# A change to a kernel

A Trainium2 kernel in raw Bass. Each change is traced through the code before it is run; then its result is given, and at the end why.

## The inputs

From the reference program:

~~~python
D_MODEL = 1024
BATCH = 1
SEQ = 256
DEPTH = 1
DEC_BATCH = 8
DEC_SEQ = 8
PAST_LEN = 2048
PAGE_SIZE = 128
MIX_WIDTH = D_MODEL
POOL_WIDTH = MIX_WIDTH // 2
GMLP_WIDTH = MIX_WIDTH - POOL_WIDTH
POOL_WINDOWS = (2, 4, 8, 16)
N_POOL_GROUPS = len(POOL_WINDOWS)
POOL_GROUP = POOL_WIDTH // N_POOL_GROUPS
POOL_HIST = max(POOL_WINDOWS) - 1
CHUNK = 128
N_GMLP_HEADS = 4
GMLP_HEAD = GMLP_WIDTH // N_GMLP_HEADS
IN_WIDTH = POOL_WIDTH + 2 * GMLP_WIDTH
N_EXPERT_GROUPS = 4
EXPERTS_PER_GROUP = 8
N_EXPERTS = N_EXPERT_GROUPS * EXPERTS_PER_GROUP
TOP_K_INNER = 2
D_EXPERT = D_MODEL // 2
PLE_DIM = 256
EPS = 1e-6
kernel_name = 'hybrid_pool_gmlp_hmoe_decode_step'
_drawn_inputs = setup_inputs
def setup_inputs(seed: int = 0) -> dict:
    key = jax.random.key(seed)
    ks = jax.random.split(key, 32)
    f = jnp.float32
    nrm = lambda k, shape, s: jax.random.normal(k, shape, f) * s
    gain = lambda k, shape: 1.0 + 0.05 * jax.random.normal(k, shape, f)
    return {
        'x_prompt': nrm(ks[0], (BATCH, SEQ, D_MODEL), 1.0),
        'x_sample': nrm(ks[1], (DEC_BATCH, DEC_SEQ, D_MODEL), 1.0),
        'state_pool': nrm(ks[2], (DEPTH, DEC_BATCH, POOL_HIST, POOL_WIDTH), 0.5),
        'p_prompt': nrm(ks[3], (DEPTH, BATCH, SEQ, PLE_DIM), 1.0),
        'p_sample': nrm(ks[4], (DEPTH, DEC_BATCH, DEC_SEQ, PLE_DIM), 1.0),
        'g_mix': gain(ks[5], (DEPTH, D_MODEL)),
        'w_in': nrm(ks[6], (DEPTH, D_MODEL, IN_WIDTH), D_MODEL ** -0.5),
        'w_pool': nrm(ks[7], (DEPTH, N_POOL_GROUPS, POOL_GROUP, POOL_GROUP), POOL_GROUP ** -0.5),
        'pool_scale': gain(ks[8], (DEPTH, POOL_WIDTH)),
        'g_v': gain(ks[9], (DEPTH, GMLP_WIDTH)),
        'b_v': nrm(ks[10], (DEPTH, GMLP_WIDTH), 0.02),
        'w_spatial': nrm(ks[11], (DEPTH, N_GMLP_HEADS, CHUNK, CHUNK), CHUNK ** -0.5),
        'b_spatial': gain(ks[12], (DEPTH, N_GMLP_HEADS, CHUNK)),
        'w_out': nrm(ks[13], (DEPTH, MIX_WIDTH, D_MODEL), MIX_WIDTH ** -0.5),
        'g_ffn': gain(ks[14], (DEPTH, D_MODEL)),
        'w_rg': nrm(ks[15], (DEPTH, D_MODEL, N_EXPERT_GROUPS), D_MODEL ** -0.5),
        'b_rg': nrm(ks[16], (DEPTH, N_EXPERT_GROUPS), 0.01),
        'w_re': nrm(ks[17], (DEPTH, D_MODEL, N_EXPERTS), D_MODEL ** -0.5),
        'b_re': nrm(ks[18], (DEPTH, N_EXPERTS), 0.01),
        'w_eg': nrm(ks[19], (DEPTH, N_EXPERTS, D_MODEL, D_EXPERT), D_MODEL ** -0.5),
        'w_eu': nrm(ks[20], (DEPTH, N_EXPERTS, D_MODEL, D_EXPERT), D_MODEL ** -0.5),
        'w_ed': nrm(ks[21], (DEPTH, N_EXPERTS, D_EXPERT, D_MODEL), D_EXPERT ** -0.5),
        'w_ple': nrm(ks[22], (DEPTH, PLE_DIM, D_MODEL), PLE_DIM ** -0.5),
        'g_ple': gain(ks[23], (DEPTH, D_MODEL)),
        'w_ple_gate': nrm(ks[24], (DEPTH, D_MODEL, D_MODEL), D_MODEL ** -0.5),
        'g_final': gain(ks[25], (D_MODEL,)),
    }
def setup_inputs(seed=0):
    import zlib
    import numpy as np
    out = dict(_drawn_inputs(seed))
    spreads = {}
    factors = {'b_v': 2.726, 'b_rg': 4.766, 'b_re': 5.126, 'g_ple': 7.73}
    for name, (base, spread) in spreads.items():
        noise = np.random.default_rng([zlib.crc32(name.encode()), seed]).standard_normal(out[name].shape)
        drawn = base * np.exp(spread * noise) if base else spread * noise
        out[name] = __import__('jax').numpy.asarray(drawn.astype(out[name].dtype))
    for name, factor in factors.items():
        out[name] = (out[name] * factor).astype(out[name].dtype)
    return out
~~~

## The kernel

This version passes the check below. Parts that the changes do not touch are left out, as marked.

~~~python
from contextlib import ExitStack
import numpy as np
import concourse.bass as bass
from concourse import mybir
from concourse.alu_op_type import AluOpType as ALU
ACT = mybir.ActivationFunctionType
AX = mybir.AxisListType
F32 = mybir.dt.float32
F32R = mybir.dt.float32r
BF16 = mybir.dt.bfloat16
I32 = mybir.dt.int32
U32 = mybir.dt.uint32
P = 128
D = 1024
KC = D // P
SEQ, DEC_B, DEC_L = 256, 8, 8
NS = DEC_B * DEC_L
NT = SEQ + NS
TILES = 3
ROWS = [P, P, NS]
W = 512
# ... lines 22 to 26 left out
NE = 32
PLE = 256
EPS = 1e-6
BIG = 3.0e38
# ... lines 31 to 36 stand in the diff
MBLOCKS = 8
UBLOCKS = 4
SBLOCKS = 3
SPLIT = SBLOCKS * BLOCK
UNITS = 12
ROUNDS = PAIRS + 1
HI_RING, LO_RING = 4, 3
NOWHERE = 4096.0
EMPTY = 1024
def need(eng, sem, value):
    if not (isinstance(value, int) and value <= 0):
        eng.wait_ge(sem, value)
def chain(eng, sem):
    count = [0]
    def link(ins):
        count[0] += 1
        ins.then_inc(sem, 1)
        eng.wait_ge(sem, count[0])
    return link
def build(nc, x_prompt, x_sample, state_pool, p_prompt, p_sample, g_mix, w_in, w_pool, pool_scale,
# ... lines 57 to 60 left out
    with ctx:
        ctx.enter_context(nc.allow_non_contiguous_dma(reason="small transposed weights"))
        def sem(name):
            return ctx.enter_context(nc.semaphore(name))
        hn_rows = nc.dram_tensor("hn_rows", (NT, D), F32, kind="Internal").ap()
        moe_rows = nc.dram_tensor("moe_rows", (2 * NT, D), F32, kind="Internal").ap()
# ... lines 67 to 73 left out
        w_gate_v = w_ple_gate[0].rearrange("(p k) n -> p (k n)", k=KC)
        def sb(name, shape, dt=F32, stack=ctx):
            return stack.enter_context(nc.sbuf_tensor(name, shape, dt))
        ring = sb("ring", [P, RING, MBLOCKS * BLOCK])
# ... lines 78 to 84 stand in the diff
        cw = sb("cw", [P, 2, TILES])
# ... lines 86 to 94 stand in the diff
            def sa(name, shape, dt=F32):
                return sb(name, shape, dt, mixer)
            perm = sa("perm", [P, TILES, KC, P])
            nT = sa("nT", [P, KC, TILES * P])
            mixT = sa("mixT", [P, KC, NT])
            vt = sa("vt", [P, TILES, W])
            g_row = sa("g_row", [P, D])
# ... lines 102 to 110 left out
        with ExitStack() as experts:
            hi = sb("hi", [P, HI_RING, SPLIT], F32R, experts)
            lo = sb("lo", [P, LO_RING, SPLIT], F32R, experts)
            xr = sb("xr", [P, KC, 2, 2, HALF], F32R, experts)
            xz = sb("xz", [P, 2, 2, P], F32, experts)
            h32 = sb("h32", [P, 4, P], F32, experts)
# ... lines 117 to 124 stand in the diff
        gv_row, bv_row = ring[:, 5, 2 * D:2 * D + W], ring[:, 5, 2 * D + W:3 * D]
        wsp = small_w[:, 0:W].rearrange("p (h s) -> p h s", h=NG)
        hist = small_w[0:DEC_B * HIST, W:2 * W]
# ... lines 128 to 139 left out
        h_half = xg[0:NS, 0:BLOCK]
# ... lines 141 to 143 left out
        junk = win[:, :, :, :].rearrange("p a g n -> p (a g n)")[:, 0:TILES * D].rearrange(
            "p (t d) -> p t d", t=TILES)
        zp = ext[:, :, HIST:EXT_S]
# ... lines 147 to 162 stand in the diff
            a = taken[0]
            taken[0] += n
            assert taken[0] <= NG * EXT
# ... lines 166 to 168 left out
        grp, grp_x, grp_w = take_t(8), take_t(NG), take_t(NG)
        em, oh1, oh2, tmp = take_t(NE), take_t(NE), take_t(NE), take_t(NE)
        top, top_n, g_n = take_t(8), take_t(8), take_t(8)
# ... lines 172 to 177 stand in the diff
        ps = ctx.enter_context(nc.psum_tensor("ps", [P, 8, 512], F32))
        p_gu, p_t, p_y, p_x = ps[:, 0:2, :], ps[:, 2, :], ps[:, 3:5, :], ps[:, 5:7, :]
        IDX, FIRST_IDX, LOGITS, LOGIT_ROWS, PLACES = 7, 4, 6, 7, 5
        p_t = p_t[:, 0:2 * 4 * SLOTS].rearrange("p (g j s) -> p g j s", g=2, j=4)
        h_bank, hn_bank = (4, 2, 0), (6, 4, 2)
        def at_half(t, half):
            return slice(half * NS, half * NS + NS) if t == TILES - 1 else slice(0, P)
# ... lines 185 to 212 left out
        iota_s, sel_r, idx_s, rows_r, most_r = (sem(n) for n in (
# ... lines 214 to 219 left out
        y_copied, y_added, y_scat = sem("y_copied"), sem("y_added"), sem("y_scattered")
        cur_in, cur_out, x_gath = sem("gather_rows_set"), sem("scatter_rows_set"), sem("x_gathered")
# ... lines 222 to 230 left out
        def over_pass(eng, one_pass):
            one_pass(0)
            eng.wait_ge(most_r, 1)
# ... lines 234 to 249 left out
        def wait_for_buffer(eng, n, u, last, size):
            if last:
                before = u + (UNITS - 1 - u) // size * size
                eng.wait_ge(unit_done, (n - 1) * UNITS + before + 1)
            elif not (isinstance(n, int) and n * UNITS + u < size):
                eng.wait_ge(unit_done, n * UNITS + u - size + 1)
        @block.sync
        def _(sp):
# ... lines 258 to 280 left out
            def load_round(n, i, q, first, last):
                for slot in range(RING):
                    if has(2 * slot, first, last):
                        sp.wait_ge(wo_s, 3)
                        sp.wait_ge(unit_done, (n - 1) * UNITS + 2 * slot + 2)
                        kind, of_b = ((0, 0), (1, 0), (2, -1), (0, 1), (1, 1), (2, 0))[slot]
                        src = expert_w[kind][bass.ds(i * 2 + of_b, 1), :, :].rearrange("o p n -> (o p) n")
                        if last:
                            cut = UBLOCKS * BLOCK
                            sp.dma_start(ring[:, slot, 0:cut], src[:, 0:cut]).then_inc(raw_in[slot], 16)
                            sp.dma_start(ring[:, slot, cut:], src[:, cut:]).then_inc(last_in, 16)
# ... lines 292 to 302 left out
            def store_hn(t):
                sp.wait_ge(normed, 3 + t + 1)
                sp.dma_start(hn_rows[t * P:t * P + ROWS[t], :],
                             perm[0:ROWS[t], t].rearrange("p k q -> p (k q)")).then_inc(hn_out, 16)
            def first_round(n, i, q, first, last):
# ... lines 308 to 319 left out
            def one_pass(q):
                def step(n, i, q, first, last):
                    (first_round if isinstance(n, int) and n == 0 else load_round)(n, i, q, first, last)
                over_rounds(sp, q, step)
# ... lines 324 to 327 left out
            for s in range(2):
                sp.wait_ge(unit_done, UNITS * (PAIRS - 1) + 2 * (3 + s) + 2)
                sp.dma_start(ring[:, 3 + s, :], w_gate_v[:, 4 * D * s:4 * D * (s + 1)]).then_inc(gate_in, 16)
            sp.wait_ge(unit_done, UNITS * PAIRS)
# ... lines 332 to 338 stand in the diff
                                 moe_rows[c * NT + t * P:c * NT + t * P + r, :]).then_inc(moe_in[t][c], 16)
            for t, r in enumerate(ROWS):
                sp.wait_ge(y_s, t + 1)
# ... lines 342 to 347 left out
        def _(pool):
            link = chain(pool, pool_c)
            link(nc.gpsimd.memset(ident[:, :], 0.0))
            nc.gpsimd.affine_select(out=ident[:, :], in_=ident[:, :], compare_op=ALU.not_equal, fill=1.0,
                                    base=0, pattern=[[-1, P]], channel_multiplier=1).then_inc(ident_s, 1)
# ... lines 353 to 357 left out
            for base in (0, -HALF):
                link(nc.gpsimd.affine_select(out=fold[:, :], in_=fold[:, :], compare_op=ALU.not_equal,
                                             fill=1.0, base=base, pattern=[[-1, SLOTS]],
                                             channel_multiplier=1))
# ... lines 362 to 367 stand in the diff
            nc.gpsimd.memset(row_out[:, :], EMPTY).then_inc(const_s, 1)
            nc.gpsimd.memset(ones, 1.0).then_inc(const_s, 1)
            pool.wait_ge(wsp_f, 2)
            nc.gpsimd.affine_select(out=bd, in_=bd, compare_op=ALU.is_ge, fill=0.0, base=0,
                                    pattern=[[0, NG], [1, NS]], channel_multiplier=-1).then_inc(bd_ready, 1)
            pool.wait_ge(row_in_s, 16)
            nc.gpsimd.tensor_copy(
                bss.rearrange("p (h b l) -> p h b l", h=NG, b=DEC_B),
                bsp[:, :, 0:DEC_L].unsqueeze(2).to_broadcast([1, NG, DEC_B, DEC_L])).then_inc(bd_ready, 1)
            nc.gpsimd.affine_select(out=wsT[:, :, :], in_=wsT[:, :, :], compare_op=ALU.is_ge, fill=0.0,
                                    base=0, pattern=[[0, NG], [1, P]],
                                    channel_multiplier=-1).then_inc(ws_masked, 1)
# ... lines 380 to 382 left out
            link(nc.gpsimd.iota(tok_f[:, :, 0], [[0, TILES]], base=0, channel_multiplier=1,
                                allow_small_or_imprecise_dtypes=True))
            link(nc.gpsimd.iota(tok_f[:, :, 1], [[P, TILES]], base=-EMPTY, channel_multiplier=0,
                                allow_small_or_imprecise_dtypes=True))
            link(nc.gpsimd.tensor_copy(tok[:, :, 0:2], tok_f))
# ... lines 388 to 416 stand in the diff
                    pool.wait_ge(rows_r, 2 * q + 2)
                    pool.sem_inc(turns, 1)
# ... lines 419 to 426 stand in the diff
                        last = nc.gpsimd.memset(buf[:, c], 0.0)
                last.then_inc(pads, 1)
            def one_pass(q):
                if isinstance(q, int):
                    pool.wait_ge(normed, 6)
                slot_numbers()
                if isinstance(q, int):
                    pool.wait_ge(lg_s, 1)
                    zero(xr[:, :, :, :, SLOTS:HALF].bitcast(F32), xz[:, :, :, SLOTS:P],
                         h32[:, :, SLOTS:P], hr[:, :, :, SLOTS:HALF].bitcast(F32))
                pool.wait_ge(rows_r, 2 * q + 1)
# ... lines 438 to 444 stand in the diff
                pool.sem_inc(turns, 1)
            over_pass(pool, one_pass)
            nc.gpsimd.memset(spare[:, 0:1], 0.0).then_inc(scattered, 1)
        @block.tensor
        def _(pe):
            mm = nc.tensor.matmul
            def tr(out, in_):
                k = in_.shape[0]
                return nc.tensor.transpose(out, in_, ident[0:k, 0:k])
            pe.wait_ge(ident_s, 1)
            def transposes(t, r, bank, m):
                for k in range(KC):
                    last = tr(ps[:, bank + k // 4, (k % 4) * P:(k % 4) * P + m], perm[0:m, t, k, :])
# ... lines 458 to 466 left out
            for g in range(NG):
                for k in range(KC):
                    last = mm(ps[:, 4 + g, 0:NT], w_a[:, k, g * P:(g + 1) * P], nT[:, k, 0:NT],
# ... lines 470 to 520 left out
            for g in range(NG):
                mm(ps[:, 4 + g, 0:NT], wpl[:, g, :], mixT[:, g, :], start=True, stop=True).then_inc(pl_s, 1)
# ... lines 523 to 555 left out
            def logits(t, r):
                pe.wait_ge(nT_f, 3 + t + 1)
                for k in range(KC):
                    last = mm(ps[0:NG + NE, LOGITS, t * P:t * P + r], rt[:, k, :], nT[:, k, t * P:t * P + r],
# ... lines 560 to 572 left out
            for t in range(TILES):
                last = tr(ps[:, LOGIT_ROWS, t * (NG + NE):(t + 1) * (NG + NE)], lgT[:, t * P:(t + 1) * P])
            last.then_inc(lg_s, 1)
            def ple_product(n):
                t, half = n // 2, n % 2
                if n == 0:
                    pe.wait_ge(ple_in, 16)
                    pe.wait_ge(nT_f, 6)
                need(pe, ple_f, n - 1 if n > 3 else 0)
                for k in range(2):
                    done = mm(ps[0:ROWS[t], ple_bank[n], :], pT[:, k, t * P:t * P + ROWS[t]],
# ... lines 584 to 589 stand in the diff
                for c in range(t + 1):
                    mm(ps[:, PLACES, t * NE:(t + 1) * NE], before if c == t else ones_b, memb[:, c, :],
                       start=c == 0, stop=c == t)
            for c in range(TILES):
                last = mm(ps[:, PLACES, TILES * NE:(TILES + 1) * NE], ones_b, memb[:, c, :],
# ... lines 595 to 612 stand in the diff
                slot, e, down = u // 2, u // 6, u % 6 >= 4
                for b in range(UBLOCKS):
                    blk = (u % 2) * UBLOCKS + b
                    if down:
                        out, z = p_y[:, blk % 2, :], h32[:, blk // 2, :]
# ... lines 618 to 623 left out
                    cut = slice(b * BLOCK, (b + 1) * BLOCK)
                    if b < SBLOCKS:
                        mm(out, parts, hi[:, u % HI_RING, cut], start=begin, stop=False)
                        done = mm(out, parts, lo[:, u % LO_RING, cut], start=False, stop=end)
                    else:
                        done = mm(out, z, ring[:, slot, blk * BLOCK:(blk + 1) * BLOCK],
                                  start=begin, stop=end)
                done.then_inc(unit_done, counted(u, first, last))
            def turn_hidden(x):
                if isinstance(x, int) and x == 0:
                    pe.wait_ge(ple_f, 6)
                pe.wait_ge(gu_copied, 2 * x + 2)
                need(pe, hr_ready, x)
                for c in range(2):
                    for j in range(4):
                        done = mm(p_t[:, c, j, :], gu[:, c, j, :], fold[:, :], start=True, stop=True)
                done.then_inc(t_done, 1)
            def step(n, i, q, first, last):
                x = (q * PAIRS + i) * 2
                if not last:
                    pe.wait_ge(xr_ready, q * PAIRS + i + 1)
                for u in range(UNITS):
                    if not has(u, first, last):
                        continue
                    if u == 4:
                        pe.wait_ge(hr_ready, x)
                        pe.wait_ge(y_added, x - 1)
                    if u == 10:
                        turn_x(n + 1)
                        pe.wait_ge(hr_ready, x + 1)
                        need(pe, y_added, x)
# ... lines 655 to 674 stand in the diff
            def turn_rows(t, r):
                pe.wait_ge(nrm2, t + 1)
                need(pe, cp2, t)
# ... lines 678 to 680 left out
            for _ in range(2):
                mm(ps[:, 5, :], ident[:, :], w_ple_sb[:, 0, 0:BLOCK], start=True, stop=True)
            turn_rows(0, P)
            for t, r in enumerate(ROWS):
                pe.wait_ge(cp2, t + 1)
                for half, k in halves_by_chunk(t):
                    w = ring[:, 3 + k // 4, (k % 4) * D + half * BLOCK:(k % 4) * D + (half + 1) * BLOCK]
                    done = mm(ps[at_half(t, half), 2 * t + half, :], nT[:, k, t * P:t * P + r], w,
# ... lines 689 to 694 left out
        def _(act):
            acti = nc.scalar.activation
            def norm(t, r, col, s_sq, s_ms, s_rt, base):
                acti(junk[0:r, t, :], h[0:r, t, :], ACT.Square,
                     accum_out=stat[0:r, col, t:t + 1]).then_inc(s_sq, 1)
                act.wait_ge(s_ms, base + t + 1)
                acti(stat[0:r, col + 2, t:t + 1], stat[0:r, col + 1, t:t + 1], ACT.Sqrt).then_inc(s_rt, 1)
# ... lines 702 to 715 left out
            acti(wsT[:, :, :], ps[:, 3, :].rearrange("p (h t) -> p h t", h=NG), ACT.Copy).then_inc(wsp_f, 1)
            for t, r in enumerate(ROWS):
                act.wait_ge(v_s, t + 1)
                if t < TILES - 1:
                    acti(vt[0:r, t, :], ps[0:r, t, :], ACT.Gelu_apprx_tanh).then_inc(v_f, 1)
                else:
                    for half in range(2):
                        cut = slice(half * W // 2, half * W // 2 + W // 2)
# ... lines 724 to 726 left out
            acti(bd, ps[0:NS, 7, 0:NG * NS].rearrange("p (h t) -> p h t", h=NG), ACT.Copy).then_inc(wsp_f, 1)
            act.wait_ge(v_ms, 3)
            acti(stat[:, 6, :], stat[:, 5, :], ACT.Sqrt).then_inc(v_rt, 1)
            for g in range(NG):
# ... lines 731 to 733 left out
                acti(mixT[:, NG + g, :], ps[:, 3 + g, 0:NT], ACT.Gelu_apprx_tanh).then_inc(u_f, 1)
            act.wait_ge(small_in, 48)
            for g in range(NG):
                act.wait_ge(pl_s, g + 1)
                acti(mixT[:, g, :], ps[:, 4 + g, 0:NT], ACT.Copy, scale=psc[:, g:g + 1]).then_inc(pl_f, 1)
            for t, r in enumerate(ROWS):
                if t == TILES - 1:
                    act.wait_ge(wo_s, TILES)
                    acti(h_half, ps[at_half(t, 1), h_bank[t] + 1, :], ACT.Copy).then_inc(half_f, 1)
# ... lines 743 to 745 left out
            acti(grp_w[:, :, :], grp_x[:, :, :], ACT.Exp).then_inc(ge_s, 1)
            act.wait_ge(ex2_in, 1)
            acti(e_2[:, :, :], m_t[:, :, :], ACT.Exp).then_inc(e2_s, 1)
            def copy_ple(n):
                t, half = n // 2, n % 2
                act.wait_ge(ple_s, n + 1)
                acti(ple[0:ROWS[t], t, half * BLOCK:(half + 1) * BLOCK], ps[0:ROWS[t], ple_bank[n], :],
                     ACT.Copy).then_inc(ple_f, 1)
            def high_x(n):
# ... lines 755 to 768 stand in the diff
                elif last:
                    act.wait_ge(last_in, q * 16 + 16)
                wait_for_buffer(act, n, u, last, HI_RING)
                off = (u % 2) * UBLOCKS * BLOCK
                acti(hi[:, u % HI_RING, :], ring[:, u // 2, off:off + SPLIT],
                     ACT.Copy).then_inc(hi_ready, counted(u, first, last))
            def copy_gu(n, x, u):
                c = (u % 6) // 2
                act.wait_ge(unit_done, n * UNITS + u + 1)
                if c == 0:
                    need(act, t_done, x)
                acti(gu[:, c, :, :].rearrange("p j q -> p q j"),
                     p_gu[:, c, :].rearrange("p (q j) -> p q j", j=4), ACT.Copy).then_inc(gu_copied, 1)
            def silu(x):
                act.wait_ge(t_done, x + 1)
                need(act, hr_ready, x)
                acti(sg[:, :, :], p_t[:, 0], ACT.Silu).then_inc(silu_done, 1)
            def step(n, i, q, first, last):
                x = (q * PAIRS + i) * 2
                def high(*units):
                    for u in units:
                        high_w(n, i, q, u, first, last)
                if not first:
                    copy_gu(n - 1, x - 1, 9)
                if last:
                    high(4, 5)
# ... lines 795 to 816 stand in the diff
                if not (first or last):
                    high(4, 5)
                if not last:
                    copy_gu(n, x, 1)
                    high(6, 7)
# ... lines 822 to 828 stand in the diff
                    high(11)
                    copy_gu(n, x + 1, 7)
            def one_pass(q):
                over_rounds(act, q, step)
# ... lines 833 to 836 left out
            for t, r in enumerate(ROWS):
                act.wait_ge(scale2, t + 1)
                sig = (mixT[0:r, :, :].rearrange("p a b -> p (a b)") if t != 1 else win_flat[0:r, :])[:, 0:D]
                for half in range(2):
                    act.wait_ge(gt_s, 2 * t + half + 1)
                    rows_t = at_half(t, half)
                    acti(sig[:, half * BLOCK:(half + 1) * BLOCK], ps[rows_t, 2 * t + half, :], ACT.Sigmoid,
                         scale=stat[rows_t, 3, t:t + 1]).then_inc(sig_s, 1)
                acti(stat[0:1, 13, t:t + 1], stat[0:1, 14, t:t + 1], ACT.Sqrt)
                act.wait_ge(h3_s, 2 * t + 2)
                acti(ext_flat[0:r, 0:D], h[0:r, t, :], ACT.Square,
                     accum_out=stat[0:r, 8, t:t + 1]).then_inc(sq2, 1)
                act.wait_ge(ms2, 3 + t + 1)
                acti(stat[0:r, 10, t:t + 1], stat[0:r, 9, t:t + 1], ACT.Sqrt).then_inc(rt2, 1)
        @block.vector
        def _(dve):
            V = nc.vector
            link = chain(dve, vec_c)
            def mean_square(t, r, col, s_sq, s_ms, base):
                dve.wait_ge(s_sq, base + t + 1)
                V.tensor_scalar(stat[0:r, col + 1, t:t + 1], stat[0:r, col, t:t + 1], 1.0 / D, EPS,
                                ALU.mult, ALU.add).then_inc(s_ms, 1)
            def norm_rows(t, r, col, s_sq, s_ms, s_rt, base, gain, out, done):
                mean_square(t, r, col, s_sq, s_ms, base)
                dve.wait_ge(s_rt, base + t + 1)
# ... lines 862 to 886 left out
            for g in range(NG):
# ... lines 888 to 890 left out
                V.tensor_copy(zs[:, g, :, HIST:EXT_B],
                              ps[:, 4 + g, SEQ:NT].rearrange("p (b l) -> p b l", b=DEC_B)).then_inc(a_f, 1)
# ... lines 893 to 922 left out
            for t, r in enumerate(ROWS):
# ... lines 924 to 926 left out
                V.tensor_scalar(stat[0:r, 5, t:t + 1], mv[0:r, t, 1:2], EPS, None, ALU.add).then_inc(v_ms, 1)
# ... lines 928 to 930 left out
            for t, r in enumerate(ROWS):
# ... lines 932 to 934 left out
                V.tensor_tensor(vt[0:r, t, :], vt[0:r, t, :], bv_row[0:r], ALU.add).then_inc(v_n, 1)
# ... lines 936 to 947 left out
            for t, r in enumerate(ROWS):
                dve.wait_ge(wo_s, t + 1)
                if t < TILES - 1:
                    V.tensor_tensor(h[0:r, t, :].rearrange("p (b n) -> p b n", b=2),
                                    h[0:r, t, :].rearrange("p (b n) -> p b n", b=2),
                                    ps[0:r, h_bank[t]:h_bank[t] + 2, :], ALU.add).then_inc(h_s, 1)
                else:
                    V.tensor_tensor(h[0:r, t, 0:BLOCK], h[0:r, t, 0:BLOCK], ps[0:r, h_bank[t], :], ALU.add)
                    dve.wait_ge(half_f, 1)
                    V.tensor_tensor(h[0:r, t, BLOCK:D], h[0:r, t, BLOCK:D], h_half, ALU.add).then_inc(h_s, 1)
# ... lines 958 to 966 left out
            V.tensor_scalar(lgT[:, 0:NT], ps[0:NG + NE, LOGITS, 0:NT], b_col[:, :], None,
                            ALU.add).then_inc(lgT_f, 1)
# ... lines 969 to 987 left out
            link(V.tensor_tensor(pen, numbers[:, :, 0:NG], bc(g_n[:, :, 0:1], NG), ALU.is_equal))
            link(V.tensor_scalar(pen, pen, -1.0, BIG, ALU.add, ALU.mult))
            for t in range(TILES):
                last = V.tensor_tensor(groups(em)[:, t], groups(le)[:, t],
                                       pen[:, t, :].unsqueeze(2).to_broadcast([P, NG, NE // NG]), ALU.add)
            link(last)
            for t in range(TILES):
                last = V.max(out=top[:, t, :], in_=em[:, t, :])
            link(last)
            for t in range(TILES):
                last = V.max_index(top_u[:, t, :], top[:, t, :], em[:, t, :])
# ... lines 999 to 1001 left out
            V.tensor_tensor(oh1, numbers, bc(top_n[:, :, 0:1], NE), ALU.is_equal)
            link(V.tensor_tensor(oh2, numbers, bc(top_n[:, :, 1:2], NE), ALU.is_equal))
            link(V.tensor_tensor(memb, oh1, oh2, ALU.add))
            V.memset(memb[NS:P, 2, :], 0.0).then_inc(memb_s, 1)
            dve.wait_ge(memb_s, 1)
            link(V.tensor_scalar(tmp, memb, -NOWHERE, NOWHERE, ALU.mult, ALU.add))
            link(V.tensor_copy(tok[:, :, 2:3], top_n[:, :, 1:2]))
# ... lines 1009 to 1037 stand in the diff
            V.tensor_copy(most[:, :], m_1[:, 0, :]).then_inc(most_r, 1)
            dve.wait_ge(most_r, 1)
            dve.wait_ge(ge_s, 1)
            link(V.tensor_reduce(s_g, grp_w, AX.X, ALU.add))
            dve.wait_ge(e2_s, 1)
            link(V.tensor_scalar(m_1, e_2, 1.0, None, ALU.add))
            link(V.tensor_tensor(m_1, m_1, s_g, ALU.mult))
            link(V.reciprocal(cw[:, 0, :], m_1.rearrange("p t o -> p (t o)")))
            link(V.tensor_tensor(cw[:, 1, :], cw[:, 0, :], e_2.rearrange("p t o -> p (t o)"), ALU.mult))
            def low_x(x):
# ... lines 1048 to 1063 stand in the diff
                wait_for_buffer(dve, n, u, last, LO_RING)
                off = (u % 2) * UBLOCKS * BLOCK
                V.tensor_tensor(lo[:, u % LO_RING, :], ring[:, u // 2, off:off + SPLIT],
                                hi[:, u % HI_RING, :].bitcast(F32),
                                ALU.subtract).then_inc(lo_ready, counted(u, first, last))
            def hidden(x, units):
                dve.wait_ge(silu_done, x + 1)
                need(dve, unit_done, units)
# ... lines 1072 to 1077 left out
            def step(n, i, q, first, last):
                x = (q * PAIRS + i) * 2
                def low(*units):
                    for u in units:
                        low_w(n, u, first, last)
# ... lines 1083 to 1105 stand in the diff
                    low(*((5,) if last else (4, 5)))
# ... lines 1107 to 1113 stand in the diff
                    low(11)
            def one_pass(q):
                if not isinstance(q, int):
                    count = [0]
                    each = 6
                    def step_q(ins):
                        count[0] += 1
                        ins.then_inc(pass_c, 1)
                        dve.wait_ge(pass_c, (q - 1) * each + count[0])
                    step_q(V.tensor_scalar(place[:, :, :], place[:, :, :], float(-SLOTS), None, ALU.add))
                    first_slots(q, step_q)
                    steps[0] = step_q
                over_rounds(dve, q, step)
            over_pass(dve, one_pass)
            V.memset(spare[:, 1:2], 0.0).then_inc(experts_done, 1)
            dve.wait_ge(gl_in, 32)
            for t, r in enumerate(ROWS):
                for c in range(2):
                    dve.wait_ge(moe_in[t][c], 16)
                    V.scalar_tensor_tensor(out=h[0:r, t, :], in0=ring[0:r, c, t * D:(t + 1) * D],
                                           scalar=cw[0:r, c, t:t + 1], in1=h[0:r, t, :], op0=ALU.mult,
                                           op1=ALU.add).then_inc(h2_s, 1)
                    dve.wait_ge(h2_s, 2 * t + c + 1)
                V.tensor_tensor(perm[0:r, t].rearrange("p k q -> p q k"),
                                h[0:r, t, :].rearrange("p (q k) -> p q k", k=KC),
                                ring[0:r, 5, 0:D].rearrange("p (q k) -> p q k", k=KC), ALU.mult).then_inc(nrm2, 1)
# ... lines 1140 to 1149 left out
            for t, r in enumerate(ROWS):
                sig = (mixT[0:r, :, :].rearrange("p a b -> p (a b)") if t != 1 else win_flat[0:r, :])[:, 0:D]
                for half in range(2):
                    cut = slice(half * BLOCK, (half + 1) * BLOCK)
                    dve.wait_ge(sig_s, 2 * t + half + 1)
                    link(V.tensor_tensor(ple[0:r, t, cut], ple[0:r, t, cut], sig[:, cut], ALU.mult))
                    V.tensor_tensor(h[0:r, t, cut], h[0:r, t, cut], ple[0:r, t, cut], ALU.add).then_inc(h3_s, 1)
# ... lines 1157 to 1176 left out
~~~

## The check

Each version is built for the chip and then run in the instruction-level simulator with its race detector on. The run must end, and the outputs must be finite and agree with the reference within bounds. A version can fail by a data race, a semaphore race, a deadlock, NaN or inf, wrong values, a read of memory that it has not written, or a refusal by the build. The simulator fills memory that was never written with NaN and refuses most reads of bytes that still belong to an earlier tile.

## Change 1, to the kernel above

~~~diff
--- before.py
+++ after.py
@@ -31,6 +31,7 @@
 SLOTS = 48
 PASSES = -(-NT // SLOTS)
 HALF = 64
+ODD_END = HALF + SLOTS
 PAIRS = NE // 2
 RING = 6
 BLOCK = 512
@@ -78,7 +79,7 @@
         h = sb("h", [P, TILES, D])
         ple = sb("ple", [P, TILES, D])
         w_ple_sb = sb("w_ple_sb", [P, 2, D])
-        xg = sb("xg", [2 * SLOTS, D])
+        xg = sb("xg", [P, D])
         ident = sb("ident", [P, P])
         fold = sb("fold", [P, SLOTS])
         stat = sb("stat", [P, 16, TILES])
@@ -86,9 +87,10 @@
         place = sb("place", [P, TILES, NE])
         tok = sb("tok", [P, TILES, 3], BF16)
         e_row = sb("e_row", [P, NE])
-        row_in = sb("row_in", [SLOTS, NE + 2], I32)
-        row_out = sb("row_out", [SLOTS, NE + 2], I32)
-        cur = sb("cur", [SLOTS, 3], I32)
+        e_pair = sb("e_pair", [P, PAIRS])
+        row_in = sb("row_in", [P, PAIRS + 1], I32)
+        row_out = sb("row_out", [P, PAIRS + 1], I32)
+        cur = sb("cur", [P, 2], I32)
         most = sb("most", [P, 1], I32)
         spare = sb("spare", [1, 2])
         with ExitStack() as mixer:
@@ -117,8 +119,7 @@
             hr = sb("hr", [P, 4, 2, HALF], F32R, experts)
             gu = sb("gu", [P, 2, 4, P], F32, experts)
             sg = sb("sg", [P, 4, SLOTS], F32, experts)
-            yc = sb("yc", [SLOTS, D], F32, experts)
-            yo = sb("yo", [SLOTS, D], F32, experts)
+            yo = sb("yo", [P, D], F32, experts)
         p_tok = mixT[:, 0:3, 0:PLE]
         pT = ple[:, 2, D - 2 * TILES * P:D].rearrange("p (k t) -> p k t", k=2)
         small_w = ring[:, 5, 0:2 * D]
@@ -147,16 +148,14 @@
         zs = ext[:, :, EXT_S:EXT].rearrange("p g (b n) -> p g b n", b=DEC_B)
         ple_bank = (0, 1, 2, 3, 2, 3)
         win_flat = win[:, :, :, :].rearrange("p a g n -> p (a g n)")
-        n_sel = TILES * SLOTS * NE // 2
+        n_sel = TILES * NE * HALF // 2
         memb = win_flat[:, 0:TILES * NE // 2].bitcast(BF16).rearrange("p (t e) -> p t e", t=TILES)
         at = 436
-        place_b = win_flat[:, at:at + TILES * NE // 2].bitcast(BF16).rearrange("p (t e) -> p t e", t=TILES)
-        at += TILES * NE // 2
-        r_a, r_b = (win_flat[0:SLOTS, at + n * NE:at + (n + 1) * NE] for n in range(2))
-        at += 2 * NE
-        sel = win_flat[:, at:at + n_sel].bitcast(BF16).rearrange("p (t s e) -> p t s e", t=TILES, s=SLOTS)
+        sel = win_flat[:, at:at + n_sel].bitcast(BF16).rearrange("p (t e s) -> p t e s", t=TILES, e=NE)
         at += n_sel
-        sel_s = win_flat[:, at:at + SLOTS * NE // 2].bitcast(BF16).rearrange("p (s e) -> p s e", s=SLOTS)
+        place_b = win_flat[:, at:at + TILES * NE].bitcast(BF16).rearrange("p (t e d) -> p t e d", t=TILES, d=2)
+        at += TILES * NE
+        slot_no = win_flat[:, at:at + HALF // 2].bitcast(BF16)
         ext_flat = ext[:, :, :].rearrange("p g n -> p (g n)")
         taken = [NG * EXT - 588]
         def take(n, parts=P):
@@ -172,6 +171,7 @@
         top_u, g_u = take_t(8).bitcast(U32), take_t(8).bitcast(U32)
         s_g, m_1, m_t, e_2 = (take_t(1) for _ in range(4))
         pen = take_t(NG)
+        r_a, r_b = (em.rearrange("p t e -> p (t e)")[:, n * PAIRS:(n + 1) * PAIRS] for n in range(2))
         taken[0] += taken[0] % 2
         before, ones_b = low_ones[:, 0, :], low_ones[:, 1, :]
         tok_f = cols[:, 68:68 + 2 * TILES].rearrange("p (t c) -> p t c", t=TILES)
@@ -332,7 +332,7 @@
             for c, g in enumerate((g_ple, g_final.rearrange("(o d) -> o d", o=1))):
                 sp.dma_start(ring[:, 5, c * D:(c + 1) * D], g.partition_broadcast(P).rearrange(
                     "q o d -> q (o d)")).then_inc(gl_in, 16)
-            sp.wait_ge(y_scat, 16 * NE)
+            sp.wait_ge(y_scat, 16 * PAIRS)
             for t, r in enumerate(ROWS):
                 for c in range(2):
                     sp.dma_start(ring[0:r, c, t * D:(t + 1) * D],
@@ -362,6 +362,9 @@
             link(nc.gpsimd.memset(xg[:, :], 0.0))
             link(nc.gpsimd.iota(e_row[:, :], [[1, NE]], base=0, channel_multiplier=0,
                                 allow_small_or_imprecise_dtypes=True))
+            for e in range(2):
+                link(nc.gpsimd.iota(e_pair[e * HALF:(e + 1) * HALF, :], [[2, PAIRS]], base=e, channel_multiplier=0,
+                                    allow_small_or_imprecise_dtypes=True))
             link(nc.gpsimd.iota(up_n, [[1, 16]], base=1, channel_multiplier=0,
                                 allow_small_or_imprecise_dtypes=True))
             nc.gpsimd.memset(row_in[:, :], EMPTY).then_inc(const_s, 1)
@@ -388,29 +391,29 @@
             nc.gpsimd.affine_select(out=before, in_=ones_b, compare_op=ALU.is_gt, fill=0.0, base=0,
                                     pattern=[[1, P]], channel_multiplier=-1).then_inc(const_s, 1)
             def slot_numbers():
-                nc.gpsimd.iota(sel_s, [[1, SLOTS], [0, NE]], base=0, channel_multiplier=0,
-                               allow_small_or_imprecise_dtypes=True).then_inc(iota_s, 1)
+                nc.gpsimd.iota(slot_no[:, 0:SLOTS], [[1, SLOTS]], base=0, channel_multiplier=0,
+                               allow_small_or_imprecise_dtypes=True)
+                nc.gpsimd.memset(slot_no[:, SLOTS:HALF], -1.0).then_inc(iota_s, 1)
             def gather(x, i):
                 need(pool, x_done, x)
                 pool.sem_inc(turns, 1)
-                nc.gpsimd.tensor_copy(cur[:, 0:2], row_in[:, bass.ds(i * 2, 2)]).then_inc(cur_in, 1)
+                nc.gpsimd.tensor_copy(cur[:, 0:1], row_in[:, bass.ds(i, 1)]).then_inc(cur_in, 1)
                 pool.wait_ge(hn_out, 16 * TILES)
                 pool.wait_ge(cur_in, x + 1)
                 pool.sem_inc(turns, 1)
-                for e in range(2):
-                    nc.gpsimd.indirect_dma_start(
-                        xg[e * SLOTS:(e + 1) * SLOTS, :], None, hn_rows,
-                        bass.IndirectOffsetOnAxis(cur[:, e:e + 1].bitcast(U32), 0),
-                        bounds_check=NT - 1, oob_is_err=False).then_inc(x_gath, 16)
-            def scatter(x, i):
-                need(pool, y_scat, x * 16)
+                nc.gpsimd.indirect_dma_start(
+                    xg[0:ODD_END, :], None, hn_rows,
+                    bass.IndirectOffsetOnAxis(cur[0:ODD_END, 0:1].bitcast(U32), 0),
+                    bounds_check=NT - 1, oob_is_err=False).then_inc(x_gath, 16)
+            def scatter(m, i):
+                need(pool, y_scat, m * 16)
                 pool.sem_inc(turns, 1)
-                nc.gpsimd.tensor_copy(cur[:, 2:3], row_out[:, bass.ds(i, 1)]).then_inc(cur_out, 1)
-                pool.wait_ge(cur_out, x + 1)
-                pool.wait_ge(y_added, x + 1)
+                nc.gpsimd.tensor_copy(cur[:, 1:2], row_out[:, bass.ds(i, 1)]).then_inc(cur_out, 1)
+                pool.wait_ge(cur_out, m + 1)
+                pool.wait_ge(y_added, m * 2 + 2)
                 pool.sem_inc(turns, 1)
                 nc.gpsimd.indirect_dma_start(
-                    moe_rows, bass.IndirectOffsetOnAxis(cur[:, 2:3].bitcast(U32), 0), yo[:, :], None,
+                    moe_rows, bass.IndirectOffsetOnAxis(cur[0:ODD_END, 1:2].bitcast(U32), 0), yo[0:ODD_END, :], None,
                     bounds_check=2 * NT - 1, oob_is_err=False).then_inc(y_scat, 16)
             def step(n, i, q, first, last):
                 if first:
@@ -419,8 +422,7 @@
                 if not last:
                     gather(n + 1, i + 1)
                 if not first:
-                    for e in range(2):
-                        scatter((q * PAIRS + i) * 2 - 2 + e, i * 2 - 2 + e)
+                    scatter(q * PAIRS + i - 1, i - 1)
             def zero(*bufs):
                 for buf in bufs:
                     for c in range(buf.shape[1]):
@@ -438,7 +440,7 @@
                 pool.sem_inc(turns, 1)
                 gather(q * ROUNDS, 0)
                 over_rounds(pool, q, step)
-                pool.wait_ge(y_scat, (q + 1) * (16 * NE))
+                pool.wait_ge(y_scat, (q + 1) * (16 * PAIRS))
                 pool.sem_inc(turns, 1)
                 nc.gpsimd.memset(spare[:, 0:1], 0.0).then_inc(pass_done, 1)
                 pool.wait_ge(pass_done, q + 1)
@@ -584,6 +586,7 @@
                               w_ple_sb[:, k, half * BLOCK:(half + 1) * BLOCK], start=k == 0, stop=k == 1)
                 done.then_inc(ple_s, 1)
             ple_product(0)
+            ple_product(1)
             pe.wait_ge(memb_s, 1)
             pe.wait_ge(const_s, 4)
             for t in range(TILES):
@@ -595,18 +598,19 @@
                           start=c == 0, stop=c == TILES - 1)
             last.then_inc(pos_s, 1)
             def pick_slots(q, n):
-                bank, experts_n = ((FIRST_IDX, 2), (IDX, NE))[n]
+                bank, pairs_n = ((FIRST_IDX, 1), (IDX, PAIRS))[n]
                 pe.wait_ge(sel_r, 2 * q + n + 1)
-                for e in range(experts_n):
+                for i in range(pairs_n):
                     for t in range(TILES):
-                        last = mm(ps[0:SLOTS, bank, 3 * e:3 * e + 3], sel[:, t, :, e], tok[:, t, :],
+                        both = sel[:, t, 2 * i:2 * i + 2, :].rearrange("p e s -> p (e s)")
+                        last = mm(ps[:, bank, 3 * i:3 * i + 3], both, tok[:, t, :],
                                   start=t == 0, stop=t == TILES - 1)
                 last.then_inc(idx_s, 1)
             def turn_x(x):
-                pe.wait_ge(x_gath, (x + 1) * 32)
+                pe.wait_ge(x_gath, (x + 1) * 16)
                 for k in range(KC):
-                    last = tr(p_x[:, k // 4, (k % 4) * P:(k % 4) * P + 2 * SLOTS],
-                              xg[:, k * P:(k + 1) * P])
+                    last = tr(p_x[:, k // 4, (k % 4) * P:(k % 4) * P + ODD_END],
+                              xg[0:ODD_END, k * P:(k + 1) * P])
                 last.then_inc(x_done, 1)
             def multiply(n, u, first, last):
                 pe.wait_ge(lo_ready, n * UNITS + u + 1)
@@ -655,20 +659,20 @@
                     if not last and u == 6:
                         turn_hidden(x)
                     multiply(n, u, first, last)
-                    if first and u == 3:
+                    if first and u == 3 and not isinstance(q, int):
                         pick_slots(q, 1)
                 if not last:
                     turn_hidden(x + 1)
             def one_pass(q):
                 pick_slots(q, 0)
                 if isinstance(q, int):
-                    for n in (1, 2, 3):
-                        ple_product(n)
+                    ple_product(2)
+                    ple_product(3)
+                    pick_slots(q, 1)
+                    ple_product(4)
+                    ple_product(5)
                 pe.wait_ge(most_r, 1)
                 turn_x(q * ROUNDS)
-                if isinstance(q, int):
-                    ple_product(4)
-                    ple_product(5)
                 pe.wait_ge(pads, 1)
                 over_rounds(pe, q, step)
             over_pass(pe, one_pass)
@@ -755,14 +759,15 @@
                 act.wait_ge(x_done, n + 1)
                 for e in range(2):
                     last = acti(xr[:, :, e, 0, 0:SLOTS],
-                                p_x.rearrange("p b (k s) -> p (b k) s", s=P)[:, :, e * SLOTS:(e + 1) * SLOTS],
+                                p_x.rearrange("p b (k s) -> p (b k) s", s=P)[:, :, e * HALF:e * HALF + SLOTS],
                                 ACT.Copy)
                 last.then_inc(xhi_done, 1)
-            def copy_y(x, units):
+            def copy_y(m, e, units):
                 act.wait_ge(unit_done, units)
-                need(act, y_added, x)
-                acti(yc[:, :].rearrange("p (b n) -> p b n", b=2), p_y[HALF:HALF + SLOTS, :, :],
-                     ACT.Copy).then_inc(y_copied, 1)
+                need(act, y_scat, m * 16)
+                mine, other = e * HALF, (1 - e) * HALF
+                acti(yo[mine:mine + SLOTS, :].rearrange("p (b n) -> p b n", b=2),
+                     p_y[other:other + SLOTS, :, :], ACT.Copy).then_inc(y_copied, 1)
             def high_w(n, i, q, u, first, last):
                 if u % 2 == 0:
                     act.wait_ge(raw_in[u // 2], (q * PAIRS + i) * 16 + (16 if u in (4, 10) else 32))
@@ -795,22 +800,21 @@
                 if isinstance(n, int) and n == 0:
                     act.wait_ge(hn_out, 16 * TILES)
                     act.wait_ge(lg_s, 1)
-                    high(0)
-                    copy_ple(0)
-                    high(1)
-                    for m in (1, 2, 3):
-                        copy_ple(m)
+                    for u in range(2):
+                        high(u)
+                        copy_ple(2 * u)
+                        copy_ple(2 * u + 1)
+                    high(2, 3)
+                    copy_ple(4)
+                    copy_ple(5)
                     act.wait_ge(pads, 1)
                     high_x(n)
-                    copy_ple(4)
-                    copy_ple(5)
-                    high(2)
                 elif not last:
                     high_x(n)
                     high(0, 1, 2)
                 if not first:
-                    copy_y(x - 2, (n - 1) * UNITS + 12)
-                if not last:
+                    copy_y(q * PAIRS + i - 1, 0, (n - 1) * UNITS + 12)
+                if not last and not (isinstance(n, int) and n == 0):
                     high(3)
                 if not first:
                     silu(x - 1)
@@ -822,7 +826,7 @@
                     copy_gu(n, x, 3)
                     high(8, 9)
                 if not first:
-                    copy_y(x - 1, n * UNITS + 6)
+                    copy_y(q * PAIRS + i - 1, 1, n * UNITS + 6)
                 if not last:
                     high(10)
                     silu(x)
@@ -1009,29 +1013,30 @@
             dve.wait_ge(pos_s, 1)
             link(V.tensor_tensor(place[:, :, :], tmp,
                                  ps[:, PLACES, 0:TILES * NE].rearrange("p (t e) -> p t e", t=TILES), ALU.add))
-            def choose(e_end):
+            def choose(a, b):
+                n, two = 2 * (b - a), HALF // 2
+                mine = slot_no.rearrange("p (s d) -> p s d", d=2).unsqueeze(1).to_broadcast([P, n, two, 2])
                 for t in range(TILES):
                     last = V.tensor_tensor(
-                        sel[:, t, :, 0:e_end], sel_s[:, :, 0:e_end],
-                        place_b[:, t, 0:e_end].unsqueeze(1).to_broadcast([P, SLOTS, e_end]), ALU.is_equal)
+                        sel[:, t, 2 * a:2 * b, :].rearrange("p e (s d) -> p e s d", d=2), mine,
+                        place_b[:, t, 2 * a:2 * b, :].unsqueeze(2).to_broadcast([P, n, two, 2]), ALU.is_equal)
                 last.then_inc(sel_r, 1)
             def first_slots(q, step):
                 dve.wait_ge(iota_s, q + 1)
-                step(V.tensor_copy(place_b, place[:, :, :]))
-                choose(2)
+                step(V.tensor_copy(place_b, place[:, :, :].unsqueeze(3).to_broadcast([P, TILES, NE, 2])))
+                choose(0, 1)
                 dve.wait_ge(idx_s, 2 * q + 1)
-                out = ps[0:SLOTS, FIRST_IDX, 0:6].rearrange("p (e c) -> p e c", c=3)
-                step(V.tensor_scalar(r_a[:, 0:2], out[:, :, 0], float(EMPTY), None, ALU.add))
-                V.tensor_tensor(row_in[:, 0:2], r_a[:, 0:2], out[:, :, 1], ALU.add).then_inc(rows_r, 1)
+                step(V.tensor_scalar(r_a[:, 0:1], ps[:, FIRST_IDX, 0:1], float(EMPTY), None, ALU.add))
+                V.tensor_tensor(row_in[:, 0:1], r_a[:, 0:1], ps[:, FIRST_IDX, 1:2], ALU.add).then_inc(rows_r, 1)
             def all_slots(q, step):
                 dve.wait_ge(idx_s, 2 * q + 2)
                 dve.wait_ge(cur_in, q * ROUNDS + 1)
-                out = ps[0:SLOTS, IDX, 0:3 * NE].rearrange("p (e c) -> p e c", c=3)
+                out = ps[:, IDX, 0:3 * PAIRS].rearrange("p (i c) -> p i c", c=3)
                 step(V.tensor_scalar(r_a, out[:, :, 0], float(EMPTY), None, ALU.add))
                 step(V.tensor_tensor(r_a, r_a, out[:, :, 1], ALU.add))
-                step(V.tensor_tensor(r_b, out[:, :, 2], e_row[0:SLOTS, :], ALU.is_equal))
-                V.tensor_copy(row_in[:, 0:NE], r_a)
-                V.scalar_tensor_tensor(out=row_out[:, 0:NE], in0=r_b, scalar=float(NT), in1=r_a,
+                step(V.tensor_tensor(r_b, out[:, :, 2], e_pair[:, :], ALU.is_equal))
+                V.tensor_copy(row_in[:, 0:PAIRS], r_a)
+                V.scalar_tensor_tensor(out=row_out[:, 0:PAIRS], in0=r_b, scalar=float(NT), in1=r_a,
                                        op0=ALU.mult, op1=ALU.add).then_inc(rows_r, 1)
             first_slots(0, link)
             link(V.tensor_reduce(m_1[:, 0, :], ps[:, PLACES, TILES * NE:(TILES + 1) * NE], AX.X, ALU.max))
@@ -1048,16 +1053,16 @@
                 dve.wait_ge(xhi_done, x + 1)
                 src = p_x.rearrange("p b (k s) -> p (b k) s", s=P)
                 for e in range(2):
-                    cut = slice(e * SLOTS, (e + 1) * SLOTS)
+                    cut = slice(e * HALF, e * HALF + SLOTS)
                     V.tensor_tensor(xr[:, :, e, 1, 0:SLOTS], src[:, :, cut],
                                     xr[:, :, e, 0, 0:SLOTS].bitcast(F32), ALU.subtract)
                     last = V.tensor_copy(xz[:, :, e, 0:SLOTS], src[:, UBLOCKS - 1:KC:UBLOCKS, cut])
                 last.then_inc(xr_ready, 1)
-            def add_y(x):
+            def add_y(x, e):
                 dve.wait_ge(y_copied, x + 1)
-                need(dve, y_scat, x * 16)
-                V.tensor_tensor(yo[:, :].rearrange("p (b n) -> p b n", b=2), p_y[0:SLOTS, :, :],
-                                yc[:, :].rearrange("p (b n) -> p b n", b=2), ALU.add).then_inc(y_added, 1)
+                mine = slice(e * HALF, e * HALF + SLOTS)
+                y = yo[mine, :].rearrange("p (b n) -> p b n", b=2)
+                V.tensor_tensor(y, p_y[mine, :, :], y, ALU.add).then_inc(y_added, 1)
             steps = [link]
             def low_w(n, u, first, last):
                 dve.wait_ge(hi_ready, n * UNITS + u + 1)
@@ -1083,23 +1088,24 @@
                 if isinstance(n, int) and n == 0:
                     dve.wait_ge(v_out, 16)
                     dve.wait_ge(wo_s, 3)
+                    choose(1, PAIRS)
                     low(0, 1)
+                    all_slots(q, steps[0])
+                    low(2)
                     low_x(0)
-                    choose(NE)
-                    low(2)
                 elif not last:
                     low_x(q * PAIRS + i)
                     low(0, 1)
                     if first:
-                        choose(NE)
+                        choose(1, PAIRS)
                     low(2)
                 if last:
                     low(4)
                 if not first:
-                    add_y(x - 2)
+                    add_y(x - 2, 0)
                 if not last:
                     low(3)
-                if first:
+                if first and not isinstance(q, int):
                     all_slots(q, steps[0])
                 if not first:
                     hidden(x - 1, n * UNITS)
@@ -1107,7 +1113,7 @@
                 if not last:
                     low(6, 7, 8, 9)
                 if not first:
-                    add_y(x - 1)
+                    add_y(x - 1, 1)
                 if not last:
                     low(10)
                     hidden(x, n * UNITS + 6)
~~~

### Trace

1. The hunks, in order.
   - Constants: `ODD_END = 112`.
   - Buffers: `xg` goes to 128 rows. `e_pair` is new. `row_in` and `row_out` become [128, 17], and `cur` becomes [128, 2]. `yc` is gone and `yo` has 128 rows.
   - Views in `win_flat`: `sel` is now (t, e, s) with 64 slots, `place_b` is doubled, and `slot_no` replaces `sel_s`. `r_a` and `r_b` move into `em`.
   - SP: the wait on `y_scat` is `16 * PAIRS`.
   - Pool: `e_pair` iotas, `slot_numbers`, one gather and one scatter per pair.
   - PE: `ple_product(1)` is earlier, `pick_slots` works by pair (M=128), `turn_x` takes 112 rows, and the first pass is reordered.
   - ACT: `high_x` cuts at 64, `copy_y` writes into `yo`, and round 0 is reordered.
   - DVE: `choose(a, b)`, `first_slots`, `all_slots`, `low_x`, `add_y` in place, and round 0 is reordered.

2. Space. `yc` frees 4096 bytes per partition, `row_in` and `row_out` free 136 together, `cur` frees 4, and `e_pair` adds 64. The total falls. Inside `win_flat` the views end at 436 + 3072 + 96 + 32 = 3636 words, against 436 + 48 + 64 + 2304 + 768 = 3620 before. The declaration of `win` is left out. If it is two planes of NG x EXT with EXT = 271 + 184 = 455, it has 3640 words, which fits; the printed lines do not prove this.

3. `choose`. `slot_no` viewed as (32, 2) broadcasts to [P, n, 32, 2]. `place_b[:, t, 2a:2b, :].unsqueeze(2)` gives the same shape, and so does the `sel` output. The first call fills experts 0–1 and the second fills 2–31, so the second does not touch what `pick_slots(q, 0)` reads. `slot_no` is written by an iota without an increment and then by a memset with `iota_s`. Both are Pool instructions on disjoint columns, and ScalarE/VectorE/GpSimdE queues are strict FIFO, per core on Pool (the Trainium skill's TensorE page). The final memset's completion needs all eight cores, each of which served its share of the iota first. Closed.

4. Do slots 48–63 pick anything? They carry -1.0. In pass 0 `place` is a count of at least 0 for members and at least 4096 otherwise, so no equality holds. The product row is 0, and `r_a` = 1024 is beyond NT-1 = 319. For pair 0, `r_b` may be 1 (0 equals `e_pair` 0), giving 1344 > 639, also out of bounds. In a later pass `place` falls by 48, so a member with count 47 becomes exactly -1 and matches all sixteen pad slots. They would then scatter `yo` rows 48–63 over that token's row. This is a real fault, but only if a pass 1 runs.

5. Does pass 1 run? Later passes depend on `most`, the largest expert count. There are 320 tokens with two choices over 32 experts, so the mean is 20. `b_rg` and `b_re` have spreads near 0.05 against logits near 1. Binomial spread is about 4.3, and a common offset from the mixer widens it somewhat. Reaching 49 is unlikely for these inputs, though not excluded.

6. Pad rows in pass 0. `xg` is memset on all rows, and `h_half` later puts finite values in rows 0–63, so `turn_x` on 112 rows reads written bytes. `high_x` and `low_x` take columns 0–47 and 64–111. `yo[0:ODD_END]` includes rows 48–63, which neither `copy_y` nor `add_y` writes. Their indices are 1024 or more, and `oob_is_err=False` skips them, so the bytes do not land. Whether the simulator objects to the covered source range is not settled by the printed lines. The experts' buffers also appear to reuse the mixer's space. This remains a risk.

7. `e_pair`: partitions 0–63 hold 2i and 64–127 hold 2i+1. Slot s of expert 2i+e lands on partition 64e+s, so the comparison with the second choice is right. `tok` values (p, 128t-1024, expert) are exact in BF16. The r steps number 1 + 2 + 3 = 6, and `each = 6` agrees.

8. `pick_slots`: `ps[:, 7, 3i:3i+3]` is 48 columns, M = 128, N = 3. Each three-matmul group closes before the next opens, so clearing bits of the bank by `start` harms no open sum. Bank 7's earlier content, the logit rows, was consumed by DVE before `memb_s`, on which PE waited.

9. Could the new first pass deadlock? PE: `pick_slots(0,0)`, products 2 and 3, `pick_slots(0,1)` waiting `sel_r` 2. DVE reaches `choose(1, PAIRS)` after `first_slots`, `most_r`, `ge_s`, `e2_s`, `v_out` and `wo_s`; none needs a later PE item. `low(0, 1)` needs ACT's `high(0)`, `high(1)`. ACT's copies 0 and 1 need products 0 and 1, issued before `pos_s`. `all_slots` waits `idx_s` 2 and `cur_in` 1; Pool makes the latter after `rows_r` 1. Product 4 needs `ple_f` 3 and product 5 needs 4, both met by copies 0–3. ACT's `high(2, 3)` use two fresh `hi` buffers. `low(2)`, `high_x`, `low_x`, then `low(3)` waiting `unit_done` 1 is met by unit 0. Closed.

10. PSUM banks. Product 1 uses bank 1 after `nT_f` 6, which follows h tile 2 and hence `half_f`. Expert units write banks 0 and 1 only after PE has waited `ple_f` 4. Bank 2 is guarded by `ple_f` 6 in `turn_hidden`. Bank 3's first down product follows that. Bank 5 is read by the `most` reduction before `most_r`, and `turn_x` waits for that. Bank 4 is read by `first_slots` before then as well.

11. Gather. At x = 0 there is one DMA and `x_gath` 16; PE waits `(x+1)*16`. The next gather waits `x_done`, so one is in flight, and `cur` column 0 and `xg` are free. `all_slots` rewrites `row_in` only after `cur_in` 1, and the gather of round 1 waits `rows_r` 2.

12. Scatter and `yo`. For m = 0, `copy_y(0, 0)` writes rows 0–47 from PSUM 64–111, `y_copied` 1, and `add_y(0, 0)` waits 1. Then rows 64–111 come from PSUM 0–47, and `y_added` reaches 2; the scatter waits `m*2+2` = 2. At m = 7 both copies wait `y_scat` 112, so scatter 6 has finished reading `yo`. That scatter needs `y_added` 14, made a round earlier, and its waits for `y_scat` 96 and, through the gather before it, `x_done` 8 are met by then too, so no cycle arises. The last is m = 15: `y_added` 32, `y_scat` 256 = 16*PAIRS. Each `add_y` takes one PSUM input and one SBUF input on the same partitions, which is legal.

13. `r_a` and `r_b` take 32 of `em`'s 96 columns. `em`'s readers are `max` and `max_index`, well before and followed by linked steps; `oh1` and `oh2` use `numbers` and `top_n`.

14. Weighing. Pass 0 closes in order, counts and banks. Two conditional risks remain: the -1 collision if an expert has more than 48 tokens, and the unwritten `yo` rows 48–63 under the scatter's source. The riskiest new access is that scatter, closed by its out-of-range indices with `bounds_check=2 * NT - 1`. A pass is the likelier result.

Verdict before the run: it passes the check (chance of passing: 66 in 100).

### Result

The version read memory that it had not written, or went out of bounds.

~~~text
RuntimeError: Attempt to read data for sbuf tensor yo (id: 46) accessed memory that's potentially conflicting with
  - win (line 77, 
~~~

## Trying a fix

Step 6 found this: the refused read of `yo`, whose bytes still belong to `win`, is the scatter's source rows 48–63; the message is cut after `line 77`. `copy_y` must write all 64 rows, since padded `p_y` products already exist there and its waits already order reuse.

~~~diff
--- before.py
+++ after.py
@@ -767,6 +767,6 @@
                 need(act, y_scat, m * 16)
                 mine, other = e * HALF, (1 - e) * HALF
-                acti(yo[mine:mine + SLOTS, :].rearrange("p (b n) -> p b n", b=2),
-                     p_y[other:other + SLOTS, :, :], ACT.Copy).then_inc(y_copied, 1)
+                acti(yo[mine:mine + HALF, :].rearrange("p (b n) -> p b n", b=2),
+                     p_y[other:other + HALF, :, :], ACT.Copy).then_inc(y_copied, 1)
             def high_w(n, i, q, u, first, last):
                 if u % 2 == 0:
~~~

Down products write all 128 rows of `p_y`, likely with zeros in the pad rows because `zero` clears the pads of `hr` and `h32`. The copy then covers rows 0–63 and 64–127 before `y_added` releases the scatter, and no count or space changes. Left-out lines could still hide an overlap between the added rows and live mixer bytes. The -1 collision of step 4 remains for a second pass only. A pass is likely. Chance of passing: 83 in 100.

The patched version passed the check.

The pass confirms that filling the pad rows removes the refused read; the patched version was not run on a chip. It cures the fault and gives up no part of the change; ACT copies 32 extra rows per pair. "`copy_y` must write all 64 rows" is too strong: with the one scatter of 112 rows kept, only rows 48–63 still had to be written, and an ordered clear of them would also serve. Zeros in the pads rest partly on left-out lines.

## Why change 1 failed

The deciding rule is the check's own: most reads of bytes that still belong to an earlier tile are refused, and out-of-range indices do not exempt the source. Before the change `yo` had 48 rows, all written before each scatter took them.

In pass 0 the pad indices are 1024 or more against `bounds_check=2 * NT - 1` = 639, so by the code's design a chip would drop those rows, and only the checker objects. This is not run.

The trace in hindsight. Step 6 found the exact bytes: "rows 48–63, which neither `copy_y` nor `add_y` writes". It then left the matter as "not settled by the printed lines". The check's stated rule settles it once those bytes belong to another tile, and the same step noted that the expert buffers appear to reuse the mixer's space.

Step 14 then ranked an access certain in the first scatter as a "conditional" risk, and called it closed by `bounds_check`. That bounds the destination index, not the source range. Step 12 counted the `yo` rows correctly but closed only their ordering.

The collision in step 4 is sound and conditional on a pass 1: a member with count 47 becomes -1 and equals the pad value in `slot_no`. The patched version keeps that memset, so the collision remains. Only an even expert's pad rows, 48–63, lie in the scatter's source; an odd expert's, 112–127, do not. The token's real row was scattered in pass 0, which ends with the wait on `y_scat`, so the pad rows of pass 1 would overwrite its result, with zeros if those rows of `yo` are zero; this was not run.

To carry over. When packing two blocks of rows with a gap into one buffer, compare the full source range of each DMA with the rows actually written. Bounds-checked destination indices do not excuse unwritten source rows in this checker.
